# A change to a kernel

A Trainium2 kernel in Tile. Each change is traced through the code before it is run; then its result is given, and at the end why.

## The inputs

From the reference program:

~~~python
D_MODEL = 1024
BATCH = 1
SEQ = 512
DEPTH = 2
N_MIXERS = 2
N_CONV_LAYERS = (DEPTH + 1) // 2
N_MLA_LAYERS = DEPTH // 2
N_DENSE_LAYERS = (DEPTH + 1) // 2
N_MOE_LAYERS = DEPTH // 2
CONV_WIDTH = 3
N_HEADS = 8
QK_NOPE_DIM = 128
QK_ROPE_DIM = 64
QK_HEAD_DIM = QK_NOPE_DIM + QK_ROPE_DIM
V_HEAD_DIM = 128
Q_LORA_RANK = 384
KV_LORA_RANK = 256
ROPE_THETA = 10000.0
Q_BLOCK = 128
D_FF_DENSE = 2816
N_EXPERTS = 8
TOP_K = 2
D_FF_EXPERT = 2048
EPS = 1e-6
kernel_name = "hybrid_shortconv_mla_moe_trunk"
_drawn_inputs = setup_inputs
def setup_inputs(seed: int = 0) -> dict:
    key = jax.random.key(seed)
    ks = jax.random.split(key, 24)
    f32 = jnp.float32
    res_scale = (2 * DEPTH) ** -0.5
    def w(k, shape, fan_in, extra=1.0):
        return jax.random.normal(k, shape, f32) * (fan_in ** -0.5) * extra
    def gain(k, shape):
        return 1.0 + 0.02 * jax.random.normal(k, shape, f32)
    x = jax.random.normal(ks[0], (BATCH, SEQ, D_MODEL), f32)
    start = jax.random.randint(ks[1], (BATCH, 1), 0, 4096, dtype=jnp.int32)
    positions = (start + jnp.arange(SEQ, dtype=jnp.int32)[None, :]).astype(jnp.int32)
    return {
        "x": x,
        "positions": positions,
        "norm_mix": gain(ks[2], (DEPTH, D_MODEL)),
        "norm_ffn": gain(ks[3], (DEPTH, D_MODEL)),
        "conv_w_in": w(ks[4], (N_CONV_LAYERS, D_MODEL, 3 * D_MODEL), D_MODEL),
        "conv_w": w(ks[5], (N_CONV_LAYERS, CONV_WIDTH, D_MODEL), CONV_WIDTH),
        "conv_w_out": w(ks[6], (N_CONV_LAYERS, D_MODEL, D_MODEL), D_MODEL, res_scale),
        "mla_w_down": w(ks[7], (N_MLA_LAYERS, D_MODEL, Q_LORA_RANK + KV_LORA_RANK + QK_ROPE_DIM), D_MODEL),
        "mla_q_a_norm": gain(ks[8], (N_MLA_LAYERS, Q_LORA_RANK)),
        "mla_kv_a_norm": gain(ks[9], (N_MLA_LAYERS, KV_LORA_RANK)),
        "mla_w_uq": w(ks[10], (N_MLA_LAYERS, Q_LORA_RANK, N_HEADS * QK_HEAD_DIM), Q_LORA_RANK),
        "mla_w_ukv": w(ks[11], (N_MLA_LAYERS, KV_LORA_RANK, N_HEADS * (QK_NOPE_DIM + V_HEAD_DIM)), KV_LORA_RANK),
        "mla_q_norm": gain(ks[12], (N_MLA_LAYERS, QK_HEAD_DIM)),
        "mla_k_norm": gain(ks[13], (N_MLA_LAYERS, QK_HEAD_DIM)),
        "mla_w_o": w(ks[14], (N_MLA_LAYERS, N_HEADS * V_HEAD_DIM, D_MODEL), N_HEADS * V_HEAD_DIM, res_scale),
        "ffn_w_gate": w(ks[15], (N_DENSE_LAYERS, D_MODEL, D_FF_DENSE), D_MODEL),
        "ffn_w_up": w(ks[16], (N_DENSE_LAYERS, D_MODEL, D_FF_DENSE), D_MODEL),
        "ffn_w_down": w(ks[17], (N_DENSE_LAYERS, D_FF_DENSE, D_MODEL), D_FF_DENSE, res_scale),
        "moe_router": w(ks[18], (N_MOE_LAYERS, D_MODEL, N_EXPERTS), D_MODEL),
        "moe_w_gate": w(ks[19], (N_MOE_LAYERS, N_EXPERTS, D_MODEL, D_FF_EXPERT), D_MODEL),
        "moe_w_up": w(ks[20], (N_MOE_LAYERS, N_EXPERTS, D_MODEL, D_FF_EXPERT), D_MODEL),
        "moe_w_down": w(ks[21], (N_MOE_LAYERS, N_EXPERTS, D_FF_EXPERT, D_MODEL), D_FF_EXPERT, res_scale),
    }
def setup_inputs(seed=0):
    import zlib
    import numpy as np
    out = dict(_drawn_inputs(seed))
    spreads = {}
    factors = {'norm_ffn': 2.747,
     'mla_q_a_norm': 8.0,
     'mla_kv_a_norm': 7.525,
     'mla_q_norm': 8.0,
     'mla_k_norm': 8.0}
    for name, (base, spread) in spreads.items():
        noise = np.random.default_rng([zlib.crc32(name.encode()), seed]).standard_normal(out[name].shape)
        drawn = base * np.exp(spread * noise) if base else spread * noise
        out[name] = __import__('jax').numpy.asarray(drawn.astype(out[name].dtype))
    for name, factor in factors.items():
        out[name] = (out[name] * factor).astype(out[name].dtype)
    return out
~~~

## The kernel

This version passes the check below. Parts that the changes do not touch are left out, as marked.

~~~python
import math
from contextlib import ExitStack
from functools import partial
from itertools import chain
import concourse.bass as bass
import concourse.tile as tile
from concourse import mybir
from concourse.bass import ds
from concourse._compat import with_exitstack
F32 = mybir.dt.float32
F32R = mybir.dt.float32r
BF16 = mybir.dt.bfloat16
# ... lines 13 to 18 left out
P = 128
T = 512
D = 1024
NB = D // P
# ... lines 23 to 25 left out
NE = 8
# ... lines 27 to 45 left out
class Stream:
# ... lines 47 to 55 left out
    def load(self, parts=None):
        src, w, _, wt = self.chunks[self.n_raw]
        pool, n = self.ring.pop(0)
        self.ring.append((pool, n))
        t = pool.tile([P, wt], F32, name="w_raw", tag="w_raw", bufs=n)
# ... lines 61 to 70 left out
    def split_hi(self):
        k = self.n_split
        _, w, lo_dt, wt = self.chunks[k]
# ... lines 74 to 77 left out
    def split_lo(self):
        k = self.n_lo
        _, w, lo_dt, wt = self.chunks[k]
# ... lines 81 to 84 left out
    def split(self, parts=None, lag=False):
# ... lines 86 to 91 left out
        _, w, lo_dt, wt = self.chunks[k]
# ... lines 93 to 118 left out
    def block(self):
        if self.j == TW:
            self.chunk()
            self.j = 0
        s = slice(self.j * P, (self.j + 1) * P)
        self.j += 1
        return self.hi[self.k][:, s], self.lo[self.k][:, s]
class Blocks:
    def __init__(self, tiles):
        self.tiles = tiles
# ... lines 129 to 131 left out
def hybrid_trunk_kernel(ctx, tc, xT_in, pos_in, vecs_in, rope_g, invf_in, ident_in, cst_in, info_in, dslot_in,
                        tab_init, w_a, w_hp, w_o, router_in, w_moe, out):
    nc = tc.nc
    mm = nc.tensor.matmul
# ... lines 136 to 154 left out
    xT = right(xtctx, "xtpool").tile([P, NB, T], F32, name="xT")
    xpool = right(xctx, "xpool")
    ws = Stream(nc, right(wctx, "rpool"), right(wctx, "wpool"), chunks, 1, 2)
    ws.limit = n_dense
    ws.raw_limit = n_dense
# ... lines 160 to 162 left out
    for kb in range(NB):
# ... lines 164 to 183 left out
    rhl = cpool.tile([P, NB, 2 * NE], F32R, name="rhl")
    def constants(pool):
# ... lines 186 to 190 left out
        rt = pool.tile([P, NB, NE], F32, name="rt", bufs=1)
# ... lines 192 to 200 left out
        tt(rt, rt, vec[:, V_FFN1:V_FFN1 + NB][:, :, None].to_broadcast([P, NB, NE]), ALU.mult)
# ... lines 202 to 218 left out
    def rows3(pss, n, xh, xl, xb=None):
        at = [(ps, kc) for ps in pss for kc in range(n)]
        while at:
            m = min(len(at), TW - ws.j % TW)
            part, at = at[:m], at[m:]
            w = [ws.block() for _ in part]
            if xb is None:
                for (ps, kc), (wh, wl) in zip(part, w):
                    mm(ps, wh, xh[:, kc, :], start=kc == 0, stop=False)
                    mm(ps, wh, xl[:, kc, :], start=False, stop=False)
                    mm(ps, wl, xh[:, kc, :], start=False, stop=kc == n - 1)
                continue
            for (ps, kc), (wh, _) in zip(part, w):
                mm(ps, wh, xh[:, kc, :], start=kc == 0, stop=False)
                mm(ps, wh, xl[:, kc, :], start=False, stop=False)
            for (ps, kc), (_, wl) in zip(part, w):
                mm(ps, wl, xb[:, kc, :], start=False, stop=kc == n - 1)
# ... lines 236 to 255 left out
    def split_x(xs, kb, g, pool, xb=None):
        xh, xl, acc = xs
# ... lines 258 to 262 left out
    def tok_sums(ps, acc):
        for tb in range(TB):
            mm(ps[:, tb:tb + 1], acc[:, tb * P:(tb + 1) * P], ones[:, 0:1], start=True, stop=True)
    rctx = ExitStack()
    rope_pool = rctx.enter_context(tc.tile_pool(name="rope", bufs=1))
    with tc.tile_pool(name="dn", bufs=1) as dn, tc.tile_pool(name="dt", bufs=2) as dt, \
            tc.tile_pool(name="dps", bufs=8, space=PSUM) as dps:
        def psum():
            return dps.tile([P, T], F32, name="ps", tag="ps")
        def norm_bcast(acc):
            ps = psum()
            mm(ps, ones, acc, start=True, stop=True)
# ... lines 275 to 283 left out
        ps = psum()
        for i in range(10):
            mm(ps, warm[:, 0:P], warm, start=i == 0, stop=i == 9)
        xs = new_xs()
        xb = dn.tile([P, NB, T], BF16, name="xb")
        rows0 = [psum() for _ in range(3)]
        first = chain(ws.split(parts[0]), ws.split(parts[1]))
        ws.manual = True
        for kb in range(NB):
# ... lines 293 to 295 left out
            split_x(xs, kb, V_MIX0, dt, xb)
            w = [ws.block() for _ in rows0]
            for ps, (wh, _) in zip(rows0, w):
                mm(ps, wh, xs[0][:, kb, :], start=kb == 0, stop=False)
                mm(ps, wh, xs[1][:, kb, :], start=False, stop=False)
            for ps, (_, wl) in zip(rows0, w):
                mm(ps, wl, xb[:, kb, :], start=False, stop=kb == NB - 1)
        list(first)
        ws.manual = False
# ... lines 305 to 311 left out
        for i in range(NB):
            pc, pu, pb = rows0 if i == 0 else [psum() for _ in range(3)]
            if i:
                rows3([pc, pu, pb], NB, xs[0], xs[1], xb)
            if i == 0:
                r = norm_bcast(xs[2])
# ... lines 318 to 336 left out
        xs = new_xs()
        xb = dn.tile([P, NB, T], BF16, name="xb")
        for fos in PAIRS:
            rows = [psum() for _ in fos]
            rows3(rows, NB, gh, gl, gb)
            for fo, ps in zip(fos, rows):
                tt(xT[:, fo, :], ps, xT[:, fo, :], ALU.add)
                split_x(xs, fo, V_FFN0, dt, xb)
        for half in range(2):
# ... lines 346 to 348 left out
            for f in range(11):
                pg, pu = psum(), psum()
                rows3([pg, pu], NB, xs[0], xs[1], xb)
                if half == 0 and f == 0:
                    r = norm_bcast(xs[2])
                g = dt.tile([P, T], F32, name="t1")
                tt(g, pg, r, ALU.mult)
                act(g, g, AF.Silu)
                u = dt.tile([P, T], F32, name="t2")
                tt(u, pu, r, ALU.mult)
                tt(u, u, g, ALU.mult)
                nc.scalar.copy(ah[:, f, :], u)
                tt(al[:, f, :], u, ah[:, f, :].bitcast(F32), ALU.subtract)
                nc.scalar.copy(ab[:, f, :], u)
            if half == 1:
                xs = new_xs()
            for fos in PAIRS:
                rows = [psum() for _ in fos]
                rows3(rows, 11, ah, al, ab)
                for fo, ps in zip(fos, rows):
                    tt(xT[:, fo, :], ps, xT[:, fo, :], ALU.add)
                    if half == 1:
                        split_x(xs, fo, V_MIX1, dt)
    man = ExitStack()
    man.enter_context(tc.manual_schedule())
    ws.manual = True
    list(ws.load())
    mctx = ExitStack()
    mp = mctx.enter_context(tc.tile_pool(name="mp", bufs=1))
    mps = mctx.enter_context(tc.tile_pool(name="mps", bufs=8, space=PSUM))
    mt = mctx.enter_context(tc.tile_pool(name="mt", bufs=2))
    m1ctx = ExitStack()
    m1 = m1ctx.enter_context(tc.tile_pool(name="m1", bufs=1))
    def psum():
        return mps.tile([P, T], F32, name="ps", tag="ps")
    def small(shape, name, bufs=2):
        return spool.tile([P] + shape, F32, name=name, tag=f"s_{name}", bufs=bufs)
    def bc(ap, shape):
        return ap[:, :, None].to_broadcast(shape)
    def split_ps(hi, lo, ps, g=None):
        if g is None:
            return [lambda: nc.scalar.copy(hi, ps), lambda: tt(lo, ps, hi.bitcast(F32), ALU.subtract)]
        return [lambda: act(hi, ps, AF.Copy, scale=g),
                lambda: stt(lo, ps, g, hi.bitcast(F32), op0=ALU.mult, op1=ALU.subtract)]
    def split_next(n=4):
        k = ws.n_split
        w = ws.chunks[k][1]
        ws.hi[k], ws.lo[k] = [ws.pool.tile([P, CW], dt, name=t, tag=t, bufs=2)
                              for t, dt in (("w_hi", F32R), ("w_lo", ws.chunks[k][2]))]
        ws.n_split += 1
        ws.n_lo += 1
        def step(i):
            c = slice(i * w // n, (i + 1) * w // n)
            hi, raw = ws.hi[k][:, c], ws.raw[k][:, c]
            nc.scalar.copy(hi, raw)
            def low():
                tt(ws.lo[k][:, c], raw, hi.bitcast(F32), ALU.subtract)
                if i == n - 1:
                    del ws.raw[k]
                    if ws.n_raw < ws.raw_limit:
                        list(ws.load())
            return [low]
        return [partial(step, i) for i in range(n)]
    slot, due = [0], []
    def emit(*items):
        now = []
        for f in items:
            for n, stage in enumerate(f() or ()):
                now.append((slot[0] + 1 + n, stage))
        ready = [x for x in due if x[0] <= slot[0]]
        due[:] = [x for x in due if x[0] > slot[0]] + now
        for _, stage in sorted(ready, key=lambda x: x[0]):
            stage()
        slot[0] += 1
    ch = mp.tile([P, 5, T], F32R, name="ch")
    cl = mp.tile([P, 5, T], F32R, name="cl")
    acc_q = m1.tile([P, T], F32, name="acc_q")
    m = cpool.tile([P, 12], F32, name="m12")
    rs = cpool.tile([P, 12], F32, name="rs12")
    r1sq = cpool.tile([P, 4], F32, name="r1sq")
    ssr = cpool.tile([P, 4], F32, name="ssr")
    sc2 = cpool.tile([P, 8], F32, name="sc2")
    r1, s_cq, s_ckv = rs[:, 0:4], rs[:, 4:8], rs[:, 8:12]
    def down_mm():
# ... lines 433 to 440 stand in the diff
        def high():
            act(ch[:, i, :], ps, AF.Copy, scale=col(g))
            act(sq, ps, AF.Square)
        def low():
            stt(cl[:, i, :], ps, col(g), ch[:, i, :].bitcast(F32), op0=ALU.mult, op1=ALU.subtract)
            if sq is not acc:
                tt(acc, acc, sq, ALU.add)
        return [high, low]
    def token_scale(c, acc, n):
        ps = psum()
        tok_sums(ps[:, 0:4], acc)
        mc = m[:, c:c + 4]
        if c:
            tt(mc, ps[:, 0:4], r1sq, ALU.mult)
            ts(mc, mc, 1.0 / n, EPS, op0=ALU.mult, op1=ALU.add)
        else:
            ts(mc, ps[:, 0:4], 1.0 / n, EPS, op0=ALU.mult, op1=ALU.add)
        rsqrt_s(rs[:, c:c + 4], mc)
        if c:
            tt(rs[:, c:c + 4], rs[:, c:c + 4], r1, ALU.mult)
        else:
            tt(r1sq, r1, r1, ALU.mult)
    def rope(dst, src, nh, which, t0=0, nt=TB, tt=tt):
        t = [tables[:, which, i, t0:t0 + nt, None, :].to_broadcast([P, nt, nh, 32]) for i in range(4)]
        a = mt.tile([P, 4, 32], F32, name="ra", bufs=1).rearrange("p (t h) d -> p t h d", h=nh)
        b = mt.tile([P, 4, 32], F32, name="rb2", bufs=1).rearrange("p (t h) d -> p t h d", h=nh)
        x1, x2 = src[:, :, :, 0:32], src[:, :, :, 32:64]
        tt(a, x1, t[0], ALU.mult)
        tt(b, x2, t[1], ALU.mult)
        tt(dst[:, :, :, 0:32], a, b, ALU.subtract)
        tt(a, x2, t[2], ALU.mult)
        tt(b, x1, t[3], ALU.mult)
        tt(dst[:, :, :, 32:64], a, b, ALU.add)
    b8 = [P, TB, 2]
    class Pair:
        def __init__(s, hp):
            s.hp = hp
            s.n_h, s.n_o = (0, 1, 2, 4)[hp], (3, 5, 6, 7)[hp]
            s.qT, s.kT, s.qr, s.kr, s.p = {}, {}, {}, {}, {}
        def begin(s):
            s.q_sb = mp.tile([P, TB, 2, 192], F32, name="q_sb")
            s.k_sb = mp.tile([P, TB, 2, P], F32, name="k_sb")
            s.v = [mt.tile([P, TB, 2, P], F32R, name=n) for n in ("vh", "vl")]
            s.ssq, s.ssk = small([TB, 2], "ssq"), small([TB, 2], "ssk")
        def arenas(s):
            s.o = [t[:, 2 * (s.hp % 2):2 * (s.hp % 2) + 2, :] for t in o_ar]
            s.qr = [t[:, 0, :] for t in qk_ar]
            s.kr = [[t[:, 1, :], t[:, 2, :]] for t in qk_ar]
            s.qTl = [t[:, 3, :] for t in qk_ar]
        def kv(s, tb):
            wh, wl = ws.hi[NA + s.n_h], ws.lo[NA + s.n_h]
            t_s = slice(tb * P, (tb + 1) * P)
            ps = psum()
            for kc in range(2):
                w_s = slice(1152 + kc * 512, 1152 + (kc + 1) * 512)
                mm(ps, ch[:, 3 + kc, t_s], wh[:, w_s], start=kc == 0, stop=False)
                mm(ps, ch[:, 3 + kc, t_s], wl[:, w_s], start=False, stop=False)
                mm(ps, cl[:, 3 + kc, t_s], wh[:, w_s], start=False, stop=kc == 1)
            pv = ps.rearrange("p (h k d) -> p h k d", h=2, k=2)
            hi, lo = split_ps(s.v[0][:, tb], s.v[1][:, tb], pv[:, :, 1, :], s_ckv[:, tb:tb + 1])
            def high():
                nc.scalar.copy(s.k_sb[:, tb], pv[:, :, 0, :])
                for h in range(2):
                    junk = mt.tile([P, 192], F32, name="junk", bufs=1)
                    act(junk[:, 0:P], pv[:, h, 0, :], AF.Square, accum_out=s.ssk[:, tb, h:h + 1])
                hi()
            return [high, lo]
        def q(s, tb):
            wh, wl = ws.hi[NA + s.n_h], ws.lo[NA + s.n_h]
            t_s = slice(tb * P, (tb + 1) * P)
            ps = psum()[:, 0:384]
            for kc in range(3):
                w_s = slice(kc * 384, (kc + 1) * 384)
                mm(ps, ch[:, kc, t_s], wh[:, w_s], start=kc == 0, stop=False)
                mm(ps, ch[:, kc, t_s], wl[:, w_s], start=False, stop=False)
                mm(ps, cl[:, kc, t_s], wh[:, w_s], start=False, stop=kc == 2)
            def copy():
                nc.scalar.copy(s.q_sb[:, tb], ps.rearrange("p (h d) -> p h d", h=2))
                for h in range(2):
# ... lines 520 to 522 left out
        def k_scales(s):
# ... lines 524 to 536 left out
        def k_scaled(s):
            for h in range(2):
                tt(s.k_sb[:, :, h, :], s.k_sb[:, :, h, :], s.a_k[:, :, h:h + 1].to_broadcast([P, TB, P]), ALU.mult)
        def q_rope(s, i):
# ... lines 541 to 544 left out
        def q_scales(s):
# ... lines 546 to 552 left out
        def transposed(s, dst, src, g=None):
            ps = psum()
            for tb in range(TB):
                nc.tensor.transpose(ps[:, tb * P:(tb + 1) * P], src(tb), ident)
            return split_ps(dst[0], dst[1], ps, g)
        def tr_kr(s, h):
            return s.transposed(s.kr[h], lambda tb: s.krh[:, tb, h].rearrange("p u d -> p (u d)"))
        def tr_qr(s):
            ps = psum()
            for tb in range(TB):
                nc.tensor.transpose(ps[:, tb * P:(tb + 1) * P], s.qro[:, tb], ident)
            own = [slice(64 * h, 64 * h + 64) for h in range(2)]
            def high():
                for h in range(2):
                    nc.scalar.copy(s.qr[h][own[h], :], ps[own[h], :])
            def low():
                for h in range(2):
                    tt(s.qr[h][own[1 - h], :], ps[own[h], :], s.qr[h][own[h], :].bitcast(F32), ALU.subtract)
            return [high, low]
        def tr_k(s, h):
            s.kT[h] = [mt.tile([P, T], F32R, name=n) for n in ("kTh", "kTl")]
            return s.transposed(s.kT[h], lambda tb: s.k_sb[:, tb, h, :], col(V_KN))
        def tr_q(s, h):
            s.qT[h] = [mt.tile([P, T], F32R, name="qTh"), s.qTl[h]]
            return s.transposed(s.qT[h], lambda tb: s.q_sb[:, tb, h, 0:P], col(V_QN))
        def scores(s, h, qb):
            n = (qb + 1) * P
            q_s = slice(qb * P, n)
            ps = psum()
            i = 0
            for a, b in ((0, 0), (0, 1), (1, 0)):
                mm(ps[:, 0:n], s.qT[h][a][:, q_s], s.kT[h][b][:, 0:n], start=i == 0, stop=False)
                i += 1
            for k in s.kr[h]:
                mm(ps[:, 0:n], s.qr[h][:, q_s], k[:, 0:n], start=False, stop=False)
            mm(ps[:, q_s], ident_b, mask_b, start=False, stop=True)
            sc = ps[:, 0:n]
            mx, rsum = small([1], "mx", 4), small([1], "rsum", 4)
            sq_ap = s.s_q[:, qb, h:h + 1]
            p = s.p[h, qb] = mt.tile([P, T], F32, name="p", bufs=4)[:, 0:n]
            def high():
                nc.vector.tensor_reduce(mx, sc, axis=AX.X, op=ALU.max)
                ts(mx, mx, sq_ap, -1.0, op0=ALU.mult, op1=ALU.mult)
            def exp():
                act(p, sc, AF.Exp, bias=mx, scale=sq_ap, accum_out=rsum)
            def scale():
                nc.vector.reciprocal(rsum, rsum)
                ts(p, p, rsum, None, op0=ALU.mult)
            return [high, exp, scale]
        def probs(s, h, qb):
            p = s.p.pop((h, qb))
            if qb == 0:
                s.pt = [mp.tile([P, TB, T], F32R, name=n) for n in ("pth", "ptl")]
            n = (qb + 1) * P
            q_s = slice(qb * P, n)
            pt = psum()
            for kb in range(qb + 1):
                nc.tensor.transpose(pt[:, kb * P:(kb + 1) * P], p[:, kb * P:(kb + 1) * P], ident)
            hi, lo = [t[:, 0:qb + 1, q_s] for t in s.pt]
            return split_ps(hi, lo, pt[:, 0:n].rearrange("p (k q) -> p k q", q=P))
        def values(s, h):
            ps = psum()
            vh, vl = s.v
            for kb in range(TB):
                k_s = slice(kb * P, T)
                mm(ps[:, k_s], vh[:, kb, h, :], s.pt[0][:, kb, k_s], start=kb == 0, stop=False)
                mm(ps[:, k_s], vh[:, kb, h, :], s.pt[1][:, kb, k_s], start=False, stop=False)
                mm(ps[:, k_s], vl[:, kb, h, :], s.pt[0][:, kb, k_s], start=False, stop=kb == TB - 1)
            return split_ps(s.o[0][:, h, :], s.o[1][:, h, :], ps)
        def out_mm(s, ps, fo):
            wh, wl = ws.hi[NA + s.n_o], ws.lo[NA + s.n_o]
            for h in range(2):
                b_s = slice((2 * fo + h) * P, (2 * fo + h + 1) * P)
                mm(ps, wh[:, b_s], s.o[0][:, h, :], start=h == 0, stop=False)
                mm(ps, wh[:, b_s], s.o[1][:, h, :], start=False, stop=False)
                mm(ps, wl[:, b_s], s.o[0][:, h, :], start=False, stop=h == 1)
        def out_row(s, fo):
            ps = psum()
            s.out_mm(ps, fo)
            return [lambda: tt(xT[:, fo, :], ps, xT[:, fo, :], ALU.add)]
    pairs = [Pair(hp) for hp in range(4)]
    p0, p1 = pairs[0:2]
# ... lines 635 to 642 stand in the diff
        for tb in range(TB):
            nc.tensor.transpose(pst[:, tb * 64:(tb + 1) * 64], kr_raw[0:64, tb * P:(tb + 1) * P], ident[0:64, 0:64])
        def copy():
            nc.vector.tensor_copy(kr_t, pst[:, 0:256].rearrange("p (t d) -> p t d", t=TB))
        def rest():
            rope(kr, kr_t[:, :, None, :], 1, 1)
            for tb in range(TB):
                junk = mt.tile([P, 192], F32, name="junk", bufs=1)
                act(junk[:, 0:64], kr_t[:, tb, :], AF.Square, accum_out=ssr[:, tb:tb + 1])
            tt(ssr, ssr, r1sq, ALU.mult)
        return [copy, rest]
    def kv_scale():
        token_scale(8, acc_kv, 256)
        tt(sc2[:, 4:8], s_ckv, s_ckv, ALU.mult)
    def q_scale():
        token_scale(4, acc_q, 384)
        tt(sc2[:, 0:4], s_cq, s_cq, ALU.mult)
    kr_raw = mt.tile([P, T], F32, name="kr_raw", tag="p", bufs=4)
    kr_t = m1.tile([P, TB, 64], F32, name="kr_t")
# ... lines 662 to 702 stand in the diff
                  W=(4, 6, 7, 8, 17, 21, 22, 24))] * 2,
           dict(n=16, S=(0, 1, 2, 3, 8, 9, 10, 11), T=(4, 5, 6, 7, 12, 13, 14, 15), V=11, W=(3, 5, 7, 9))]
    def later(f, *args):
        return lambda: [partial(f, *args)]
    def plan(hp):
        cur, nxt, prv, y = pairs[hp], pairs[hp + 1] if hp < 3 else None, pairs[hp - 1] if hp else None, lay[hp]
        f = [[] for _ in range(y["n"])]
        def put(i, *fs):
            f[i].extend(fs)
        if prv:
            put(2, partial(prv.values, 1))
            put(0 if nxt else 3, *tr(cur, "k1", "q1"))
            put(1 if nxt else 4, *tr(cur, "kr1"))
        put(y["V"], partial(cur.values, 0))
        for i, (n_s, n_t) in enumerate(zip(y["S"], y["T"])):
            put(n_t, partial(cur.probs, *divmod(i, TB)))
# ... lines 719 to 726 stand in the diff
            put(7, *tr(nxt, "k0"))
            put(8, later(nxt.q_rope, 1), *tr(nxt, "kr0"))
            put(9, later(nxt.q_scales))
            put(11, *tr(nxt, "q0"))
            put(12, *tr(nxt, "qr"))
        elif nxt:
            put(1, nxt.begin, kv[hp + 1][0])
            put(3, kv[hp + 1][1])
            put(4, kv[hp + 1][2])
            put(5, kv[hp + 1][3])
            put(6, later(nxt.k_scales))
            put(7, q[hp + 1][0])
            put(8, q[hp + 1][1])
            put(10, q[hp + 1][2])
            put(10, later(nxt.k_scaled))
            put(11, q[hp + 1][3])
            put(9, later(nxt.q_rope, 0))
            put(12, later(nxt.q_rope, 1))
            put(13, *tr(nxt, "k0"))
            put(14, *tr(nxt, "kr0"))
            put(17, *tr(nxt, "q0"))
            put(21, later(nxt.q_scales))
            put(23, *tr(nxt, "qr"))
            for i, fo in zip((12, 15, 18, 19, 21, 22, 25, 26), o):
                put(i, fo)
        else:
            for i, fo in zip((5, 6, 7, 9, 13, 14), o):
                put(i, fo)
        return f
    todo = []
    for hp in range(4):
        for i, fs in enumerate(plan(hp)):
            if i in lay[hp]["W"]:
                todo = todo or split_next()
                fs = fs + [todo.pop(0)]
            emit(*fs)
    emit(partial(pairs[2].out_row, 6))
    emit(partial(pairs[2].out_row, 7))
    emit()
    emit(partial(pairs[3].values, 1))
    while due:
        emit()
    acc = xpool.tile([P, T], F32, name="acc")
    mctx.close()
    rctx.close()
    mraw = ctx.enter_context(tc.tile_pool(name="mraw", bufs=1, reuse_waits="tile"))
    wmoe = ctx.enter_context(tc.tile_pool(name="wmoe", bufs=1, reuse_waits="tile"))
    fp = ctx.enter_context(tc.tile_pool(name="fp", bufs=2, reuse_waits="tile"))
    octx, pctx = ExitStack(), ExitStack()
    ot = octx.enter_context(tc.tile_pool(name="ot", bufs=2, reuse_waits="tile"))
    lps = pctx.enter_context(tc.tile_pool(name="lps", bufs=1, space=PSUM, reuse_waits="tile"))
    ops = pctx.enter_context(tc.tile_pool(name="ops", bufs=6, space=PSUM, reuse_waits="tile"))
    plt = lps.tile([P, T], F32, name="plt")
    misc = lps.tile([P, T], F32, name="misc")
    pl = misc[:, 0:64].rearrange("p (t k e) -> p t k e", t=TB, k=2)
    pss = misc[:, 64:64 + TB]
    pc = misc[:, 72:112].rearrange("p (t e) -> p t e", e=NE)
    ws.k, ws.ring, ws.raw_limit = n_dense - 1, [(mraw, 5)] * 5, len(chunks)
    for _ in range(5):
        list(ws.load())
    split = {}
    def logits(fo):
        xh, xl = split.pop(fo)
        mm(plt[0:2 * NE, :], rhl[:, fo, :], xh, start=fo == 0, stop=False)
        mm(plt[0:NE, :], rhl[:, fo, 0:NE], xl, start=False, stop=fo == NB - 1)
    ws.pool, ws.ahead, ws.limit, ws.manual = wmoe, 2, len(chunks), True
    pieces = ws.split([256] * 8, True)
    for fo in range(NB):
        ps = ops.tile([P, T], F32, name="ps", tag="ps")
        pairs[3].out_mm(ps, fo)
        if fo >= 2:
            logits(fo - 2)
        tt(xT[:, fo, :], ps, xT[:, fo, :], ALU.add)
        xh = ot.tile([P, T], F32R, name="xhr", bufs=3)
        xl = ot.tile([P, T], F32R, name="xlr", bufs=3)
        nc.scalar.copy(xh, xT[:, fo, :])
        if fo > 0:
            pxh, pxl = split[fo - 1]
            tt(pxl, xT[:, fo - 1, :], pxh.bitcast(F32), ALU.subtract)
        split[fo] = xh, xl
        sq = acc if fo == 0 else ot.tile([P, T], F32, name="sq", tag="sq")
        act(sq, xT[:, fo, :], AF.Square)
        if 0 < fo < NB - 1:
            nc.gpsimd.tensor_tensor(acc, acc, sq, ALU.add)
        if fo < NB - 1:
            next(pieces)
    tt(xl, xT[:, NB - 1, :], xh.bitcast(F32), ALU.subtract)
# ... lines 814 to 816 left out
    tr = [[None, quarter(part, 1)] for part in "hl"]
    hps = []
    def rows_mm(i, ps=None):
        hf, tb = divmod(i, TB)
        ps = ps or ops.tile([P, T], F32, name="ps", tag="ps")
# ... lines 822 to 824 left out
    def rows_ev(i):
        hf, tb = divmod(i, TB)
        hi, lo = tr[0][hf][:, tb, :], tr[1][hf][:, tb, :]
# ... lines 828 to 830 left out
        hf, tb = divmod(i, TB)
# ... lines 832 to 836 left out
    logits(NB - 2)
    logits(NB - 1)
# ... lines 839 to 847 left out
    for tb in range(TB):
        nc.tensor.transpose(misc[:, tb * 2 * NE:(tb + 1) * 2 * NE], lgt[:, tb * P:(tb + 1) * P],
                            ident[0:2 * NE, 0:2 * NE])
    for tb in range(TB):
        t_s = slice(tb * P, (tb + 1) * P)
        mm(pss[:, tb:tb + 1], acc[:, t_s], ones[:, 0:1], start=tb == 0, stop=tb == TB - 1)
    rows_mm(5)
    idle = lps.tile([P, T], F32, name="plt")
    def keep_warm(n):
        for _ in range(n):
            mm(idle, ones_b, ones_b[:, None, :].to_broadcast([P, TB, P]), start=True, stop=True)
# ... lines 859 to 863 left out
    class Expert:
# ... lines 865 to 873 left out
        def find(s, e):
            ps = tps.tile([P, T], F32, name="tp", tag="tp")[:, 0:16].rearrange("p (k h i) -> p k h i", k=2, h=2)
            for k, c in enumerate((0, 3 + 3 * e)):
                for hf in range(s.nh):
                    for tb in range(TB):
                        mm(ps[0:s.hc, k, hf, 0:3], s.oh[:, tb, hf * s.hc:(hf + 1) * s.hc], info[:, tb, c:c + 3],
# ... lines 880 to 902 left out
        def load_mm(s, g):
            if g == 0:
                s.hold()
            f0, f1 = g, g + 1 if g < LOADS - 1 else NB
# ... lines 907 to 912 left out
        def load_ev(s, g):
            f0, f1 = g, g + 1 if g < LOADS - 1 else NB
# ... lines 915 to 920 left out
        def hidden_mm(s, f):
# ... lines 922 to 926 left out
            for w, x, n in ((hi, s.xe, 2 * s.cap), (lo, s.xb, s.cap)):
                for i in range(2):
                    for kc in range(NB):
                        b = (i * NB + kc) * P
                        mm(s.ps[:, i, 0:n], w[:, b:b + P], x[:, kc], start=w is hi and kc == 0,
                           stop=w is lo and kc == NB - 1)
# ... lines 933 to 947 left out
        def down_mm(s, k):
            hi, lo = s.chunk()
            kq = k % 4
            if s.nh == 1:
                if kq == 0:
                    s.dp = gps.tile([P, 2, T], F32, name="gu", tag="gu")[0:s.cap, 0]
                for j in range(4):
                    for part in range(2):
                        mm(s.dp, s.ae[:, 4 * kq + j, part, :], hi[:, j * T:(j + 1) * T],
                           start=kq + j + part == 0, stop=False)
                for j in range(4):
                    mm(s.dp, s.ab[:, 4 * kq + j, :], lo[:, j * T:(j + 1) * T], start=False, stop=kq + j == 6)
                return
            if kq == 0:
                s.dp = [gps.tile([P, 2, T], F32, name="gu", tag="gu") for _ in range(2)]
            for qs in ((0, 1), (2, 3)) if kq == 3 else ((0, 1, 2, 3),):
                for w, x, n in ((hi, s.ae, 2 * s.cap), (lo, s.ab, s.cap)):
                    for q in qs:
                        for j in range(4):
                            b = j * T + q * P
                            mm(s.dp[q // 2][:, q % 2, 0:n], w[:, b:b + P], x[:, 4 * kq + j],
                               start=w is hi and kq + j == 0, stop=w is lo and kq + j == 6)
        def down_add(s, half):
            if half == 0:
                if s.nh == 1:
                    s.yt = late[0].tile([P, 2, D], F32, name="yt", bufs=1)
                else:
                    s.y = late[0].tile([P, NB, CAP], F32, name="y")[:, :, 0:s.cap]
# ... lines 976 to 998 left out
    ws.grow(ctx.enter_context(tc.tile_pool(name="mraw2", bufs=1, reuse_waits="tile")), 1)
# ... lines 1000 to 1010 left out
    for part in range(2):
        tr[part][0] = quarter("hl"[part], 0)
# ... lines 1013 to 1018 left out
    ts(m4, pss, 1.0 / D, EPS, op0=ALU.mult, op1=ALU.add)
# ... lines 1020 to 1030 left out
    mm(pc, tri, sel, start=True, stop=False)
    for tb in range(TB):
        mm(pc[:, tb + 1:, :], ones_b, sel[:, tb:tb + 1, :].to_broadcast([P, TB - tb, NE]), start=False, stop=tb == TB - 1)
# ... lines 1034 to 1044 left out
    for tb in range(TB):
        ts(oh1[:, tb], iota[:, 0:c0], pos[:, tb, 0:1], None, op0=ALU.is_equal)
    ex[0].select(pos[:, :, 0:1])
    xe2 = ep.tile([P, NB, 2, 2, CAP], F32R, name="xe", bufs=1)
    xb2 = ep.tile([P, NB, 2, CAP], BF16, name="xb", bufs=1)
# ... lines 1050 to 1056 left out
    for part, op in enumerate((ALU.bypass, ALU.add)):
        for hf in range(2):
            nc.gpsimd.dma_start(hrow.rearrange("(t p) d -> p t d", p=P)[:, :, hf * T:(hf + 1) * T],
                                tr[part][hf].bitcast(F32), accum_op=op)
    picked = {}
    def pick(f, part):
        if part == 0:
            picked[f] = ops.tile([P, T], F32, name="ps", tag="ps")[:, 0:c0]
        for tb in range(TB):
            mm(picked[f], tr[part][f // 4][:, tb, (f % 4) * P:(f % 4 + 1) * P], oh1[:, tb],
               start=part == 0 and tb == 0, stop=part == 1 and tb == TB - 1)
    pick(0, 0)
    for f in range(NB):
        if f < NB - 1:
# ... lines 1071 to 1115 left out
        at = tmp([NO], "at")
        nc.vector.tensor_reduce(at, eq, axis=AX.X, op=ALU.add)
        tt(perm, at[:, None, :].to_broadcast([P, NO, NO]), place[:, :, None].to_broadcast([P, NO, NO]), ALU.is_equal)
        tt(eq, perm, iota[:, None, NS - 1:NE - 1].to_broadcast([P, NO, NO]), ALU.mult)
        nc.vector.tensor_reduce(at, eq, axis=AX.X, op=ALU.add)
# ... lines 1121 to 1159 left out
        at = fp.tile([P, 2], F32, name="row2f", bufs=1)[0:last.cap]
# ... lines 1161 to 1174 left out
    for e in range(NE):
        x, nxt, prv = ex[e], ex[e + 1] if e + 1 < NE else None, ex[e - 1] if e else None
        for c in range(24):
            storing = prv and prv.nh == 2 and 0 < c < 5
            loading = nxt and NF <= c < NF + LOADS
            if storing:
                prv.store_mm(c - 1)
            if loading:
                nxt.load_mm(c - NF)
# ... lines 1184 to 1190 left out
            else:
                x.down_mm(c - NF)
# ... lines 1193 to 1196 left out
                if c % 4 == 3:
                    (x.down_add if nxt else last_store)((c - NF) // 4)
            if storing:
                prv.store_ev(c - 1)
            if loading:
                nxt.load_ev(c - NF)
# ... lines 1203 to 1206 left out
            if not nxt and c == 11:
# ... lines 1208 to 1216 left out
            if e == 0:
# ... lines 1218 to 1223 left out
                if c in (2, 3):
                    nxt.select(posn[:, :, 0:1], (2 * c - 4, 2 * c - 3))
# ... lines 1226 to 1234 left out
            if nxt and c == (3 if prv and prv.nh == 1 else 6):
                nxt.find(e + 1)
                nxt.gather()
# ... lines 1238 to 1240 left out
    with tc.For_i(0, any_extra, 3):
# ... lines 1242 to 1247 left out
        slot = ep.tile(sh3, F32, name="slot", bufs=1)
# ... lines 1249 to 1257 left out
        for tb in range(TB):
# ... lines 1259 to 1262 left out
        with tc.For_i(0, NE, 1) as e:
            n_chunk = nc.values_load(extra[0:1, ds(e, 1)], min_val=0, max_val=3)
            with tc.For_i(0, n_chunk, 1) as i:
# ... lines 1266 to 1286 left out
                for k in range(NB):
                    x.down_mm(k)
# ... lines 1289 to 1292 left out
                    x.store_ev(g)
                    if g % 2:
                        x.store(g // 2)
def rope_tables(tc, cpool, mt, pos_in, invf_in, rope_g):
    nc = tc.nc
    act = nc.scalar.activation
    tt = nc.vector.tensor_tensor
    ts = nc.vector.tensor_scalar
    stt = nc.vector.scalar_tensor_tensor
    rg = cpool.tile([P, 128], F32, name="rg")
    nc.sync.dma_start(rg, rope_g)
    posi = cpool.tile([P, TB], I32, name="posi")
    nc.sync.dma_start(posi, pos_in)
    invf = cpool.tile([P, 32], F32, name="invf")
    nc.sync.dma_start(invf, invf_in)
    posf = cpool.tile([P, TB], F32, name="posf")
    nc.vector.tensor_copy(posf, posi)
    sh = [P, TB, 32]
    ang = mt.tile(sh, F32, name="ang")
    k = mt.tile(sh, F32, name="angk")
    tt(ang, posf[:, :, None].to_broadcast(sh), invf[:, None, :].to_broadcast(sh), ALU.mult)
    magic = 1.5 * 2.0 ** 23
    ts(k, ang, 1.0 / (2.0 * math.pi), magic, op0=ALU.mult, op1=ALU.add)
    ts(k, k, -magic, None, op0=ALU.add)
    rest = 2.0 * math.pi
    for i in range(6):
        q = 2.0 ** (-3 - 6 * i)
        piece = math.floor(rest / q) * q if i < 5 else rest
        rest -= piece
        stt(ang, k, -piece, ang, op0=ALU.mult, op1=ALU.add)
    lim = 3.1415925
    ts(ang, ang, lim, -lim, op0=ALU.min, op1=ALU.max)
    sin = mt.tile(sh, F32, name="sin")
    cos = mt.tile(sh, F32, name="cos")
    act(sin, ang, AF.Sin)
    act(cos, ang, AF.Sin, scale=0.5)
    tt(cos, cos, cos, ALU.mult)
    ts(cos, cos, -2.0, 1.0, op0=ALU.mult, op1=ALU.add)
    tab = cpool.tile([P, 2, 4, TB, 32], F32, name="ropetab")
    for w in range(2):
        g1 = rg[:, w * 64:w * 64 + 32][:, None, :].to_broadcast(sh)
        g2 = rg[:, w * 64 + 32:w * 64 + 64][:, None, :].to_broadcast(sh)
        tt(tab[:, w, 0], cos, g1, ALU.mult)
        tt(tab[:, w, 1], sin, g2, ALU.mult)
        tt(tab[:, w, 2], cos, g2, ALU.mult)
        tt(tab[:, w, 3], sin, g1, ALU.mult)
    return tab
def _host(inp):
    import numpy as np
    a = {k: np.asarray(v) for k, v in inp.items()}
    f = np.float32
    def fm(v):
        return np.ascontiguousarray(v.reshape(-1, P).T)
    def blocks(w):
        k, n = w.shape
        return w.reshape(k // P, P, n // P, P).transpose(2, 0, 1, 3)
    def pack(b):
        b = b.reshape(-1, TW, P, P)
        return b.transpose(0, 2, 1, 3).reshape(-1, P, TW * P)
    x = a["x"][0]
    xT = np.ascontiguousarray(x.T.reshape(NB, P, T).transpose(1, 0, 2))
    pos = np.ascontiguousarray(a["positions"].reshape(TB, P).T)
    qn, kn = a["mla_q_norm"][0], a["mla_k_norm"][0]
    vecs = np.concatenate([fm(a["norm_mix"][0]), fm(a["norm_ffn"][0]), fm(a["norm_mix"][1]), fm(a["norm_ffn"][1]),
                           fm(a["conv_w"][0][0]), fm(a["conv_w"][0][1]), fm(a["conv_w"][0][2]),
                           fm(a["mla_q_a_norm"][0]), fm(a["mla_kv_a_norm"][0]), fm(qn[:128]), fm(kn[:128])], 1)
    assert vecs.shape == (P, NV)
    rope_g = np.ascontiguousarray(np.broadcast_to(np.concatenate([qn[128:], kn[128:]])[None], (P, 128)))
    invf = np.ascontiguousarray(np.broadcast_to(
        (10000.0 ** (-np.arange(0, 64, 2) / 64.0)).astype(f)[None], (P, 32)))
    ident = np.eye(P, dtype=f)
    ci = blocks(a["conv_w_in"][0])
    ci = np.stack([ci[8:16], ci[16:24], ci[0:8]], 1)
    ci = np.concatenate([ci[0].transpose(1, 0, 2, 3).reshape(-1, P, P), ci[1:].reshape(-1, P, P)])
    co = blocks(a["conv_w_out"][0]).reshape(-1, P, P)
    g, u, d = (blocks(a[n][0]) for n in ("ffn_w_gate", "ffn_w_up", "ffn_w_down"))
    ff = []
    for h in range(2):
        s = slice(11 * h, 11 * h + 11)
# ... lines 1372 to 1378 stand in the diff
    w_hp = np.concatenate([uq, ukv], 2)
    w_o = blocks(a["mla_w_o"][0]).reshape(NB, 4, 2, P, P).transpose(1, 0, 2, 3, 4)
    w_o = pack(w_o.reshape(-1, P, P))
    router = np.ascontiguousarray(a["moe_router"][0].reshape(NB, P, NE).transpose(1, 0, 2))
    w_moe = np.empty((NE, 24, P, TW * P), f)
    for e in range(NE):
        g, u = (blocks(a[n][0, e]) for n in ("moe_w_gate", "moe_w_up"))
        w_moe[e, :16] = pack(np.stack([g, u], 1).reshape(-1, P, P))
        w_moe[e, 16:] = (a["moe_w_down"][0, e].reshape(4, 4, P, 2, T).transpose(3, 0, 2, 1, 4).reshape(8, P, TW * P))
    w_moe = w_moe.reshape(NE * 24, P, TW * P)
    tri = np.triu(np.ones((P, P), f), 1)
    causal = np.where(np.arange(P)[None, :] <= np.arange(P)[:, None], 0.0, -1e30).astype(f)
    ebase = np.broadcast_to((np.arange(NE) * ROWS - 1).astype(f)[None], (P, NE))
    lower = np.arange(NE)[None, :] < np.arange(NE)[:, None]
    least = np.broadcast_to(np.where(lower, f(0), np.finfo(f).tiny).reshape(1, 64), (P, 64))
    tok = np.arange(T, dtype=f).reshape(TB, P).T
    iota = np.broadcast_to(np.arange(1, CAP + 1, dtype=f)[None], (P, CAP))
    info = np.zeros((P, TB, 3), f)
    info[:, :, 0] = np.arange(P)[:, None]
    info[:, :, 1] = (np.arange(TB) * P)[None]
    info[:, :, 2] = 1.0
    dslot = (T + np.arange(2) * HC + np.arange(P)[:, None]).astype(f)
    short = np.broadcast_to((CAP - np.array(CAPS)).astype(f)[None], (P, NE))
    place = np.broadcast_to(np.array(RANKS, f)[None], (P, NO))
    cst = np.ascontiguousarray(np.concatenate([tri, causal, ebase, least, tok, short, place, iota], 1))
    tab = np.zeros((NE * ROWS, 16), np.int32)
    tab[:, 1] = T + np.arange(NE * ROWS) % CAP
    return dict(xT_in=xT, pos_in=pos, vecs_in=vecs, rope_g=rope_g, invf_in=invf, ident_in=ident, cst_in=cst,
                info_in=info, dslot_in=dslot, tab_init=tab, w_a=w_a, w_hp=w_hp, w_o=w_o,
                router_in=router, w_moe=w_moe)
def kernel(**inputs):
    import concourse.bacc as _bacc
    import concourse.tile as _tile
    import numpy as _np
    from concourse.bass_utils import run_bass_kernel_spmd as _run
    nc = _bacc.Bacc("TRN2", target_bir_lowering=False, num_devices=1)
    arrays, args = {}, {}
    for name, a in _host(inputs).items():
        a = _np.ascontiguousarray(a)
        arrays[name] = a
        args[name] = nc.dram_tensor(name, a.shape, mybir.dt.from_np(a.dtype), kind="ExternalInput").ap()
    args["out"] = nc.dram_tensor("out", (T + CAP, D), F32, kind="ExternalOutput").ap()
    with _tile.TileContext(nc) as tc:
        hybrid_trunk_kernel(tc, **args)
    r = _run(nc, [arrays], core_ids=[0])
    return _np.ascontiguousarray(r.results[0]["out"][:T]).reshape(1, T, D)
~~~

## The check

Each version is built for the chip and then run in the instruction-level simulator with its race detector on. The run must end, and the outputs must be finite and agree with the reference within bounds. A version can fail by a data race, a semaphore race, a deadlock, NaN or inf, wrong values, a read of memory that it has not written, or a refusal by the build. The simulator fills memory that was never written with NaN and refuses most reads of bytes that still belong to an earlier tile. Tile gives a tile its slot at its first write; tiles of one tag take their slots in the order in which the code first writes them, while other ready work may be reordered; a deadlock over slots is found when the kernel is built.

## Change 1, to the kernel above

~~~diff
--- before.py
+++ after.py
@@ -433,8 +433,19 @@
         ps = psum()
         rows3([ps], NB, xs[0], xs[1])
         return ps
-    def down(i):
-        ps = down_mm()
+    def first_two():
+        pss = [psum() for _ in range(2)]
+        w = [[ws.block() for _ in range(NB)] for _ in pss]
+        for kcs in (range(NB - 1), (NB - 1,)):
+            for ps, blocks in zip(pss, w):
+                for kc in kcs:
+                    wh, wl = blocks[kc]
+                    mm(ps, wh, xs[0][:, kc, :], start=kc == 0, stop=False)
+                    mm(ps, wh, xs[1][:, kc, :], start=False, stop=False)
+                    mm(ps, wl, xs[0][:, kc, :], start=False, stop=kc == NB - 1)
+        return kr_row(pss[0]) + down(0, pss[1])
+    def down(i, ps=None):
+        ps = ps or down_mm()
         acc = acc_q if i < 3 else acc_kv
         sq = acc if i in (0, 3) else mt.tile([P, T], F32, name="sq", tag="p", bufs=4)
         g = V_QA + i
@@ -635,8 +646,7 @@
     def tr(p, *names):
         return [partial(getattr(p, "tr_" + n[:-1]), int(n[-1])) if n[-1].isdigit() else getattr(p, "tr_" + n)
                 for n in names]
-    def kr_row():
-        ps = down_mm()
+    def kr_row(ps):
         return [lambda: nc.scalar.copy(kr_raw, ps)]
     def kr_transposed():
         pst = psum()
@@ -662,41 +672,37 @@
     kr = mp.tile([P, TB, 1, 64], F32, name="kr")
     kv, q = [[[partial(g, tb) for tb in range(TB)] for g in gs] for gs in ([p.kv for p in pairs], [p.q for p in pairs])]
     emit(*split_next())
-    emit(kr_row)
+    emit(first_two)
     emit(partial(token_scale, 0, xs[2], D))
     acc_kv = xpool.tile([P, T], F32, name="acc")
-    emit(partial(down, 3))
+    emit(partial(down, 1))
     emit(kr_transposed)
     emit(*split_next())
-    emit(partial(down, 4))
-    emit()
-    emit()
-    emit(partial(down, 0))
-    emit(kv_scale)
+    emit(partial(down, 2))
     emit(*split_next())
     p0.begin()
-    emit(partial(down, 1))
-    emit(kv[0][0])
-    emit(kv[0][1])
-    emit(partial(down, 2))
+    emit(partial(down, 3))
+    emit(partial(down, 4), q_scale)
     w = split_next()
-    emit(kv[0][2], w[0])
-    emit(kv[0][3], w[1])
+    emit(q[0][0], w[0])
+    emit(q[0][1], w[1])
+    emit(q[0][2], w[2], kv_scale)
+    emit(q[0][3], w[3], partial(p0.q_rope, 0))
     o_ar = [quarter(part, 0) for part in "hl"]
     qk_ar = [quarter(part, 1) for part in "hl"]
     for p in pairs:
         p.arenas()
-    emit(q[0][0], q_scale, w[2])
-    emit(q[0][1], p0.k_scales, w[3])
-    emit(q[0][2])
-    emit(q[0][3], p0.k_scaled)
+    emit(kv[0][0])
+    emit(kv[0][1], partial(p0.q_rope, 1))
+    emit(kv[0][2], *tr(p0, "q0"))
+    emit(kv[0][3], *tr(p0, "q1"))
     p1.begin()
-    emit(kv[1][0])
-    emit(*tr(p0, "k0", "k1"), partial(p0.q_rope, 0), partial(p0.q_rope, 1))
-    emit(*tr(p0, "kr0", "q0"), kv[1][1], p0.q_scales)
-    emit(*tr(p0, "qr", "kr1", "q1"))
-    emit(kv[1][2])
-    emit(kv[1][3])
+    emit(*tr(p0, "qr"), kv[1][0])
+    emit(kv[1][1], p0.k_scales)
+    emit(kv[1][2], p0.q_scales)
+    emit(kv[1][3], p0.k_scaled)
+    emit(q[1][0], *tr(p0, "k0"))
+    emit(*tr(p0, "kr0", "k1"))
     m1ctx.close()
     lay = [dict(n=15, S=(0, 1, 2, 3, 7, 8, 9, 10), T=(4, 5, 6, 7, 11, 12, 13, 14), V=11, W=(6, 9, 11, 13)),
            *[dict(n=28, S=(0, 3, 6, 9, 14, 17, 20, 23), T=(4, 7, 10, 13, 18, 21, 24, 27), V=16,
@@ -719,8 +725,9 @@
             f[n_s].insert(0 if nxt and hp else len(f[n_s]), partial(cur.scores, *divmod(i, TB)))
         o = [partial(prv.out_row, fo) for fo in range(NB)] if prv else None
         if hp == 0:
-            for i, tb in ((0, 0), (2, 1), (4, 2), (5, 3)):
+            for i, tb in ((0, 1), (2, 2), (4, 3)):
                 put(i, q[1][tb])
+            put(3, *tr(cur, "kr1"))
             put(1, later(nxt.k_scales))
             put(3, later(nxt.k_scaled))
             put(5, later(nxt.q_rope, 0))
@@ -1372,7 +1379,7 @@
         ff.append(np.stack([g[s], u[s]], 1).reshape(-1, P, P))
         ff.append(d[:, s].reshape(-1, P, P))
     wd = a["mla_w_down"][0]
-    md = blocks(np.concatenate([wd[:, 640:], wd[:, 640:], wd[:, 384:640], wd[:, :384]], 1)).reshape(-1, P, P)
+    md = blocks(np.concatenate([wd[:, 640:], wd[:, 640:], wd[:, :640]], 1)).reshape(-1, P, P)
     w_a = pack(np.concatenate([ci, co] + ff + [md]))
     uq = a["mla_w_uq"][0].reshape(3, P, 4, 384).transpose(2, 1, 0, 3).reshape(4, P, 1152)
     ukv = a["mla_w_ukv"][0].reshape(2, P, 4, 512).transpose(2, 1, 0, 3).reshape(4, P, 1024)
~~~

### Trace

1. Hunks in order.
- Hunk 1 adds `first_two` (two `ps` PSUM tiles, 16 weight blocks) and gives `down` an optional `ps`.
- Hunk 2: `kr_row` takes a `ps`.
- Hunk 3 reorders the MLA prologue: q before kv, `p1.begin()` and `kv[1]` before p0's k scaling and k transposes. It touches `q_sb`/`k_sb` (pool `mp`, bufs=1), the `w_hi`/`w_lo` rings, tag `p`, and the `qk_ar` arenas.
- Hunk 4: in plan 0, `q[1][1..3]` move to slots 0, 2, 4 and `kr1` to slot 3.
- Hunk 5: the host weight columns become kr, kr, q (384), kv (256).

2. Does the host order match consumption? The six row blocks are now kr, q0, q1, q2, kv0, kv1. The code consumes kr and `down(0)` in `first_two`, then `down` 1, 2, 3, 4. `V_QA + i` and `ch[:, i, :]` use the same i. The orders agree.

3. Weight chunks. One packed chunk holds 16 blocks: 8 gate/up chunks per pair group reshape to `TW * P` = 2048 columns. `w_a` has 192+64+528+48 = 832 blocks, so 52 chunks, and md starts at 784 = 49·16. `first_two` takes exactly chunk 49, `down` 1 and 2 take 50, and 3 and 4 take 51. The first `split_next()` must produce chunk 50, since its `low` stages come after the next slot's matmuls. Split 51 comes after chunk 49 is used, split 52 after `down(2)`, and split 53 after `down(4)`. Two `w_hi` slots suffice, and no chunk is overwritten while a later use is pending.

4. `first_two` accumulation. For kc 0..6, bank 0 then bank 1 run with start at kc 0; then kc 7 closes each with stop at `kc == NB - 1`. The groups sit in separate tiles, so no `first_mm` clears the other's bits; the Trainium skill's PSUM page confines that clear to one bank.

5. Stage timing, needed for everything below. `emit` calls each `f()` first, records its stages at `slot[0] + 1 + n`, then runs the stages that were already due. A stage therefore runs after the matmuls of its own slot. With split #1 at slot 0, `first_two` is slot 1: the kr copy is at 2, `down(0)` high at 3, low at 4. `kr_transposed` is slot 4, after the copy. `down(2)` is slot 6, with its low at 8; `q_scale` is slot 9, so `acc_q` is complete. `down(4)` is slot 9, low at 11; `kv_scale` is slot 12. `r1sq` is set at slot 2. These orders hold.

6. `acc_kv` is unassigned when `down(0)` runs, but `acc_q if i < 3 else acc_kv` does not evaluate it then. Tag `p` sees `kr_raw` and three `sq` tiles, four against bufs=4.

7. p0's q path. `q[0][0..3]` occupy slots 10 to 13, and `q_rope(0)` runs directly at 13. The copy of `q[0][1]` was emitted at 12, and the later plans show that rope 0 needs only token blocks 0 and 1 (there, the copy of block 2 follows it). `kv[0][0..3]` are slots 14 to 17, with `q_rope(1)` at 15 after the last copy at 14. The bodies of `q_rope`, `k_scales` and `q_scales` are left out.

8. Who holds `k_sb`? `s.k_sb = mp.tile([P, TB, 2, P], F32, name="k_sb")` comes from `mp`, opened with `bufs=1`. p0 and p1 share one slot. p1's tile gets it at its first write, `nc.scalar.copy(s.k_sb[:, tb], pv[:, :, 0, :])` in the `high` of `kv[1][0]`. `kv[1][0]` is slot 18, so that copy is emitted at slot 19.

9. When does p0 finish with `k_sb`? `k_scaled`, which rewrites it in place, is at slot 21. `tr k0` is at 22 and `tr k1` at 23. So p0's tile has accessors at 21, 22 and 23, all after p1's first write at 19. In the removed order, `kv[1][0]` was followed by `*tr(p0, "k0", "k1")` in the next slot, whose transposes are emitted before that slot's due stages; so p1's copy came last.

10. Can the wait be met? The whole prologue is under `tc.manual_schedule()`, so the written order governs each queue. The ScalarE copy at 19 waits for p0's tile to be released. The release needs the slot-23 transposes. At 20 to 22 ScalarE, behind the stalled copy, owes evictions of `kv[1]`. The VectorE `lo` stages for `kv[1]` subtract `hi`, which the same `high` writes after the blocked copy; `lo` for `kv[1][0]` is at slot 20, ahead of `k_scaled` at 21 on VectorE. So VectorE waits on ScalarE's `hi`, ScalarE waits on the slot, the slot waits on the PE transposes, and those wait on VectorE's `k_scaled`. That is a cycle with no exit on in-order queues.

11. Could reordering save it? If ready work moved past the blocked copy, `k_scaled` and the transposes could run: four `kv[1]` PSUM tiles would stay held, leaving four of eight banks. That depends on `manual_schedule` being loose, which the printed lines do not show.

12. `q_sb` for p1: its first write is the copy of `q[1][0]` at slot 23. p0's last read, `q1`, is at slot 17. No conflict there.

13. Are p0's keys ready for its first scores? `emit(q[1][0], *tr(p0, "k0"))` is slot 22: high 23, low 24. `emit(*tr(p0, "kr0", "k1"))` is slot 23: high 24, low 25. Plan 0 begins at slot 24, and `S` starts with 0, so `scores(0, 0)` is called there before any due stage. Its pair `(0, 1)` reads `s.kT[0][1]`, whose only write is emitted later in slot 24, and `for k in s.kr[h]` reads kr0 parts written at 24 and 25. No empty `emit()` stands between. This is a second fault: a read ahead of its writer. Previously `kr0` came three slots before the plan.

14. Plan 0 remainder: `kr1` at slot 3 has its low at 5, before h=1 scores at slot 7. `q[1][1]` at 0 precedes rope 0 at 6, and `q[1][3]` at 4 precedes rope 1 at 9. These close.

15. Weighing. Two faults stand. The `k_sb` slot cycle is met first in program order and is found when the kernel is built; the unwritten-key read would show only later, or if the builder reorders past the cycle. The forecast is a deadlock over the single `k_sb` slot, with a read of unwritten data as the runner-up.

Verdict before the run: it deadlocks (chance of passing: 4 in 100).

### Result

The version deadlocked.

~~~text
DeadlockException: Deadlock detected!
Tile w_raw_4370 (needed by I-4371, InstDMACopy from kernel.py::64) is waiting for a slot of tag 'w_raw' (without tag= or offset=, a tile's tag is its name) of pool 'rpool' (bufs=2); all of that tag's slots are held by w_raw_3710, w_raw_3855.
Tile k_sb_3920 (needed by I-3968, InstTensorCopy from kernel.py::513) is waiting for a slot of tag 'k_sb' (without tag= or offset=, a tile's tag is its name) of pool 'mp' (bufs=1); all of that tag's slots are held by k_sb_3674.
If the tiles on a line above must be live at the same time, raise bufs= for their tag or give some of them another tag.
  line 1428, in kernel: with _tile.TileContext(nc) as tc:
~~~

## Trying a fix

Steps 8 to 10 found it: `k_sb_3920` is p1's, blocked at line 513; `k_sb_3674` is p0's; the `w_raw` line follows. Step 13's late keys are mended as well. `kr1` likely reads a buffer that `nxt.k_scales` rewrites, so it moves ahead of that stage.

~~~diff
--- before.py
+++ after.py
@@ -698,10 +698,12 @@
     emit(kv[0][3], *tr(p0, "q1"))
     p1.begin()
-    emit(*tr(p0, "qr"), kv[1][0])
-    emit(kv[1][1], p0.k_scales)
-    emit(kv[1][2], p0.q_scales)
-    emit(kv[1][3], p0.k_scaled)
-    emit(q[1][0], *tr(p0, "k0"))
-    emit(*tr(p0, "kr0", "k1"))
+    emit(*tr(p0, "qr"), q[1][0])
+    emit(p0.k_scales)
+    emit(p0.q_scales)
+    emit(kv[1][0], p0.k_scaled)
+    emit(*tr(p0, "k0", "k1"))
+    emit(kv[1][1], *tr(p0, "kr0"))
+    emit(kv[1][2])
+    emit(kv[1][3])
     m1ctx.close()
     lay = [dict(n=15, S=(0, 1, 2, 3, 7, 8, 9, 10), T=(4, 5, 6, 7, 11, 12, 13, 14), V=11, W=(6, 9, 11, 13)),
@@ -728,5 +730,5 @@
             for i, tb in ((0, 1), (2, 2), (4, 3)):
                 put(i, q[1][tb])
-            put(3, *tr(cur, "kr1"))
+            put(1, *tr(cur, "kr1"))
             put(1, later(nxt.k_scales))
             put(3, later(nxt.k_scaled))
~~~

p1's first `k_sb` copy now follows both key transposes in slot 22, and `kr0` finishes in slot 25, before plan 0 starts at 26. `q[1][0]` is copied at 19, after p0's last `q_sb` read at 17. All `kv[1]` copies precede `nxt.k_scales`. No tile is added, so space is unchanged. The remaining risk is the left-out bodies of `q_scales`, `k_scales` and `quarter`. Chance of passing: 84 in 100.

The patched version passed the check.

The run confirms the patched order; it was not run on a chip. The patch cures the slot fault and keeps q before kv, giving up `kv[1]` matmuls in slots 18 to 20: on TensorE the calls of these slots put only the `qr` transposes and `q[1][0]`, both in slot 18. The late-key mend was not tested alone. Moving `kr1` rests on a guess at left-out lines and is unproven. `bufs=2` on `k_sb`, for 4 KiB more per partition, would also lift this wait; it was not run, whether it fits is not shown, and the late keys would remain.

## Why change 1 failed

The rule is `bufs=1` on `mp` in the code, with a slot taken at first write, as the check states: the new tile's first write waits until the old tile's last use is done. Under a manual schedule, nothing that this last use needs may stand behind that write on its queue, or wait on it through another queue. Here `k_scaled` stood behind a `lo` that needs the blocked `high`. Writing the last use first avoids this. Before the change, `kv[1][0]` stood one slot ahead of `*tr(p0, "k0", "k1")`, and its copy, a stage, was emitted after those transposes.

On a chip. The build stops while the instructions are being ordered, so no program exists and nothing reaches a chip.

The trace in hindsight. The forecast before the run was right. Steps 8 to 10 decided it: slot 19 against 21, 22 and 23, all of which recount correctly.

Step 3, "8 gate/up chunks per pair group", is false: `w_moe[e, :16]` holds 16 per expert. Step 13, "`kr0` came three slots before the plan", is false: its own slot and those of `qr`, `kv[1][2]` and `kv[1][3]` make it four.

Step 3's first split being chunk 50 rests on left-out stream lines, and step 12 on the left-out end of `q`. The result settles step 11's doubt: the order stayed strict enough to block. Step 14's "These close" never weighs `kr1` against `nxt.k_scales`, whose body is left out, so for `kr1` it is unproven.

Step 13's second fault was not run by itself. The patched version lacks it: k0 and `kr0` are emitted in slots 22 and 23, their last writes fall in 24 and 25, and `scores` starts in 26.

To carry over. When a prologue under a manual schedule is reordered, compare, for each tag, the emitted slot of a tile's first write (its stage, not its call) with that of the last use of the tile whose slot it takes; with `bufs=1` that is the previous owner. Where the write comes first, check whether that last use waits, through any queue, on work behind the write.
